# A change to a kernel

A Trainium2 kernel in raw Bass. Each change is traced through the code before it is run; then its result is given, and at the end why.

## The inputs

From the reference program:

~~~python
D_MODEL = 1024
BATCH = 1
SEQ = 512
DEPTH = 2
CHUNK = 64
MEM_LEN = 256
SGU_BLOCK = 128
A_GROUPS = 4
A_WIDTH = D_MODEL // 2
A_GROUP_DIM = A_WIDTH // A_GROUPS
POOL_WINDOWS = (2, 4, 8, 16)
B_WIDTH = D_MODEL // 2
B_GROUP_DIM = B_WIDTH // len(POOL_WINDOWS)
C_WIDTH = D_MODEL
CONV_K = 3
XATTN_HEADS = 4
XATTN_HEAD_DIM = D_MODEL // XATTN_HEADS
D_FF = ((8 * D_MODEL // 3 + 127) // 128) * 128
FFN_CONV_K = 3
LN_EPS = 1e-5
DEEPNORM_ALPHA = (2 * DEPTH) ** 0.25
DEEPNORM_BETA = (8 * DEPTH) ** -0.25
N_EVEN = (DEPTH + 1) // 2
N_ODD = DEPTH // 2
DEPTH_2 = 1
HEAD_DIM = 64
D_RWKV = 512
D_ATT = 512
D_MIX = D_RWKV + D_ATT
N_RWKV_HEADS = D_RWKV // HEAD_DIM
N_ATT_HEADS = D_ATT // HEAD_DIM
LORA_W = 64
LORA_A = 64
N_LEFT_CHUNKS = 8
BAND = (N_LEFT_CHUNKS + 1) * CHUNK
REL_CLIP = 128
N_REL = CHUNK + REL_CLIP
RMS_EPS = 1e-6
GN_EPS = 64e-5
D_SHIFT = 4 * D_RWKV + LORA_W + LORA_A
D_IN = D_SHIFT + 4 * D_ATT
_drawn_inputs = setup_inputs
def setup_inputs(seed=0):
    out = dict(first_inputs(seed))
    for name, value in second_inputs(seed + 1).items():
        if name != "x":
            out[name + "_2"] = value
    return out
def setup_inputs(seed=0):
    import zlib
    import numpy as np
    out = dict(_drawn_inputs(seed))
    spreads = {}
    factors = {'sgu_ln_g': 7.416,
     'sgu_ln_b': 8.0,
     'sgu_b': 2.964,
     'ffn_conv_b': 8.0,
     'b_ada_2': 4.616,
     'w2_2': 5.457,
     'k_k_2': 39.01,
     'k_a_2': 6.187,
     'lnx_g_2': 4.535,
     'lnx_b_2': 26.996,
     'q_norm_g_2': 8.0,
     'k_norm_g_2': 8.0,
     'rel_bias_2': 6.832}
    for name, (base, spread) in spreads.items():
        noise = np.random.default_rng([zlib.crc32(name.encode()), seed]).standard_normal(out[name].shape)
        drawn = base * np.exp(spread * noise) if base else spread * noise
        out[name] = jnp.asarray(drawn.astype(out[name].dtype))
    for name, factor in factors.items():
        out[name] = (out[name] * factor).astype(out[name].dtype)
    return out
~~~

## The kernel

This version passes the check below. Parts that the changes do not touch are left out, as marked.

~~~python
from contextlib import ExitStack
import concourse.bass as bass
from concourse import mybir
F = mybir.dt.float32
FR = mybir.dt.float32r
ALU = mybir.AluOpType
ACT = mybir.ActivationFunctionType
AX = mybir.AxisListType
P = 128
D = 1024
T = 512
DFF = 2816
ALPHA = 4.0 ** 0.25
NR = 4
NH = 5
# ... lines 16 to 27 left out
        self.sem, self.step, self.engine, self.latest = sem, step, engine, latest
        self.counted, self.values, self.n = counted, {}, 0
    def up(self, *names):
        self.n += self.step
        for name in names:
            self.values[name] = self.n
        self.latest[self.engine] = (self.sem, self.n)
        return self.sem, self.step
    def at(self, name):
        return self.sem, 1 if self.counted is None else self.counted[name]
class Banks:
# ... lines 39 to 47 left out
    def tile(self, name):
        return self.tiles[self.place[name]]
    def vacant(self, name):
        old = self.former[name]
        if old is None or self.counted is None:
            return []
        return [self.counted[old]]
    def empties(self, name, sig, *events):
        got = sig.up(*events)
        self.values[name] = (sig.sem, sig.n)
        return got
def build(nc, I, out):
    with ExitStack() as ctx:
        def sb(name, shape, dt=F):
            return ctx.enter_context(nc.sbuf_tensor(name, shape, dt))
        XR = sb("XR", [P, 4, D])
        RAW = [sb(f"RAW{i}", [P, 2, 512]) for i in range(NR)]
        GB = sb("GB", [P, 2048])
# ... lines 66 to 70 left out
        SCR = sb("SCR", [P, 3136])
        CST = sb("CST", [P, 144])
        VEC = sb("VEC", [P, 384])
        SM = sb("SM", [P, 256])
        with ExitStack() as operands:
            XH, XL = [operands.enter_context(nc.sbuf_tensor(name, [P, 8, T], FR)) for name in ("XH", "XL")]
# ... lines 77 to 95 left out
        for engines in (None, nc):
            latest, sigs = {}, {}
            def sig(name, engine, step=1):
                if name not in sigs:
                    sigs[name] = Sig(semaphore(name), step, engine, latest, counted and counted[0][name])
# ... lines 101 to 115 left out
def programs(nc, I, out, sig, ps, latest, XR, XH, XL, RAW, WH, WL, VH, VL, MH, ML, GB, BIG, BIGR, LATE, LATER, LAST, SCR, SCRR, CST,
             VEC, SM, d_x, d_g, d_b, d_rel, d_sum, d_tok):
    ident = CST[:, 0:128]
    invc = CST[:, 128:144]
    nhalf = SM[:, 0:32]
    stats = SM[:, 64:112].rearrange("p (t j s) -> p t j s", t=4, j=2)
    mv = SM[:, 112:120].rearrange("p (t s) -> p t s", s=2)
    vr, rs = SM[:, 120:124], SM[:, 124:128]
# ... lines 124 to 139 left out
        at, got = 0, []
# ... lines 141 to 144 left out
    def w_block(stage, w, c0, n=512, rows=1024):
# ... lines 146 to 148 left out
    def w_columns(stage, w, c0, n, wide=128):
# ... lines 150 to 216 left out
        w_fast(l)
    for name, c0, n in (("k", 512, 512), ("w", 2048, 128), ("r", 0, 512), ("v", 1024, 512), ("aq", 2176, 512),
                        ("ak", 2688, 512), ("g", 1536, 512), ("av", 3200, 512), ("ag", 3712, 512)):
        (w_block if name in ("k", "aq", "ak", "av") else w_columns)(("in2", name), I["w_in_2"][0], c0, n)
    for b in range(2):
        w_block(("out2", b), I["w_out_2"][0], 512 * b)
# ... lines 223 to 229 stand in the diff
        return RAW[raw_of[i]]
    def halves_of(i):
        return WH[half_of[i]], WL[half_of[i]]
    def columns(x, n=128):
        return x[:, :, :].rearrange("p a (b n) -> p (a b) n", n=n)
    w_in = [sig(f"w_in{i}", "dma", 16) for i in range(NR)]
    w_hi, w_lo = sig("w_hi", "A"), sig("w_lo", "V")
    gemm, turn = sig("gemm", "PE"), sig("turn", "PE")
    x_hi, x_lo = sig("x_hi", "A"), sig("x_lo", "V")
# ... lines 239 to 241 left out
    gb_in, mixw_in = sig("gb_in", "dma", 16), sig("mixw_in", "dma", 16)
    rel_in, rel_out, early_in = [sig(n, "dma", 16) for n in ("rel_in", "rel_out", "early_in")]
    ada_in = [sig(f"ada_in{i}", "dma", 16) for i in range(4)]
    kv_out = sig("kv_out", "A")
    start_v = sig("start_v", "V")
    ln_v, ln_g = sig("ln_v", "V"), sig("ln_g", "G")
    mix_pe, mix_a, mix_v, mix_g = sig("mix_pe", "PE"), sig("mix_a", "A"), sig("mix_v", "V"), sig("mix_g", "G")
    xa_pe, xa_a, xa_v = sig("xa_pe", "PE"), sig("xa_a", "A"), sig("xa_v", "V")
    ffn_a, ffn_v = sig("ffn_a", "A"), sig("ffn_v", "V")
    ada_pe, ada_v, ada_g = sig("ada_pe", "PE"), sig("ada_v", "V"), sig("ada_g", "G")
    c_a = sig("c_act", "A")
    sum_in = {name: [sig(f"sum_{name}{g}", "dma", 16) for g in range(2)] for name in ("t1", "t2", "t3", "t4")}
    tok_out, tok_in = sig("tok_out", "dma", 16), [sig(f"tok_in{i}", "dma", 16) for i in range(3)]
    dn_a = sig("dn_a", "A")
    made = {"hi": 0, "lo": 0, "w": 0}
    def hi_to(e, n):
        while made["hi"] < min(n, n_chunks):
            i = made["hi"]
            w = chunks[i][1]
            e.wait_ge(*w_in[raw_of[i]].at(i))
            if before(half_of, i) is not None:
                e.wait_ge(*gemm.at(("used", before(half_of, i))))
            if half_of[i] > 2 and i >= n_out2:
                e.wait_ge(*x_lo.at(("y2", 7)))
            e.activation(halves_of(i)[0][:, :, 0:w], raw(i)[:, :, 0:w], ACT.Copy).then_inc(*w_hi.up(i))
            made["hi"] += 1
    def lo_to(e, n):
        while made["lo"] < min(n, n_chunks):
            i = made["lo"]
            w = chunks[i][1]
            wh, wl = halves_of(i)
            e.wait_ge(*w_hi.at(i))
            e.tensor_tensor(wl[:, :, 0:w], raw(i)[:, :, 0:w], wh[:, :, 0:w].bitcast(F),
                            ALU.subtract).then_inc(*w_lo.up(i))
            made["lo"] += 1
# ... lines 277 to 295 left out
        return e.matmul(o, ll, rh, start=False, stop=stop)
    def xa_x(kt, t):
        return XH[:, kt, 128 * t:128 * t + 128], XL[:, kt, 128 * t:128 * t + 128]
    def gemm_t(e, stage, nm, ntok=T, side=None, ready=None, order=(0, 1, 2, 3)):
        i0 = first[stage]
        bs = [ps.take((stage, m)) for m in range(nm)]
        for c in range(4):
# ... lines 303 to 308 stand in the diff
                        e.wait_ge(*w)
# ... lines 310 to 316 stand in the diff
                    if kt == 7:
                        r.then_inc(*gemm.up((stage, m), *[("used", i)] * (m == nm - 1)))
                    elif m == nm - 1 and k == 1:
                        r.then_inc(*gemm.up(("used", i)))
                if side and m == 1:
                    side()
            if side:
                side()
        ps.back(*[(stage, m) for m in order[:nm]])
    def gemm_c(e, stage, nm, side=None, per=2, each=iter(())):
        for m in range(nm):
            i = first[stage] + m
            wh, wl = [columns(w) for w in halves_of(i)]
            b = ps.take((stage, m))
            e.wait_ge(*w_lo.at(i))
            for w in ps.vacant((stage, m)):
                e.wait_ge(*w)
            for kt in range(8):
                r = mm3(e, b[:, :], wh[:, kt, :], wl[:, kt, :], XH[:, kt, :], XL[:, kt, :], kt == 0, kt == 7)
                if kt == 7:
                    r.then_inc(*gemm.up((stage, m), ("used", i)))
                next(each, None)
                if side and (kt + 1) % (8 // per) == 0:
                    side()
            ps.back((stage, m))
    def keys_pe(e, l, *parts, ready=None):
        for n in parts:
            i = first["kvk", l, n]
            wh, wl = [columns(w) for w in halves_of(i)]
            b = ps.take(("kvk", l, n))
            e.wait_ge(*w_lo.at(i))
            for w in ps.vacant(("kvk", l, n)):
                e.wait_ge(*w)
            for kt in range(8):
                if ready:
                    e.wait_ge(*ready(kt))
                r = mm3(e, b[:, 0:256], wh[:, kt, :], wl[:, kt, :], MH[:, kt, :], ML[:, kt, :], kt == 0, kt == 7)
            r.then_inc(*gemm.up(("kvk", l, n), ("used", i)))
            ps.back(("kvk", l, n))
    def values_pe(e, l, n):
        bs = [ps.take(("kvv", l, n, t)) for t in range(2)]
        for c in range(2):
            i = first["kvv", l, n] + c
            wh, wl = [columns(w, 256) for w in halves_of(i)]
            e.wait_ge(*w_lo.at(i))
            for t in range(2):
                if c == 0:
                    for w in ps.vacant(("kvv", l, n, t)):
                        e.wait_ge(*w)
                ts = slice(128 * t, 128 * t + 128)
                for k in range(4):
                    kt = 4 * c + k
                    r = mm3(e, bs[t][:, 0:256], MH[:, kt, ts], ML[:, kt, ts], wh[:, k, :], wl[:, k, :], kt == 0, kt == 7)
                if c:
                    r.then_inc(*gemm.up(("kvv", l, n, t), *[("used", i)] * t))
                elif t:
                    r.then_inc(*gemm.up(("used", i)))
        ps.back(("kvv", l, n, 0), ("kvv", l, n, 1))
    def keys_act(e, l, *parts):
        for n in parts:
            hi_to(e, first["kvk", l, n] + 1)
            e.wait_ge(*gemm.at(("kvk", l, n)))
            e.activation(KT[:, n, :], ps.tile(("kvk", l, n))[:, 0:256], ACT.Copy).then_inc(
                *ps.empties(("kvk", l, n), kv_out, ("k", l, n)))
    def values_act(e, l, n):
        hi_to(e, first["kvv", l, n] + 2)
        for t in range(2):
            e.wait_ge(*gemm.at(("kvv", l, n, t)))
            e.activation(VT[:, t, 256 * n:256 * n + 256], ps.tile(("kvv", l, n, t))[:, 0:256], ACT.Copy).then_inc(
                *ps.empties(("kvv", l, n, t), kv_out, ("v", l, n, t)))
    def gemm_late(e, stage, nm, turned, order=(0, 1, 2, 3), fill=None):
        i0 = first[stage]
        bs = [ps.take((stage, m)) for m in range(nm)]
        for half in range(2):
            if half and fill:
                fill()
            e.wait_ge(*x_lo.at((turned, 2 * half + 1, 1)))
            cs = slice(256 * half, 256 * half + 256)
            for c in range(4):
                i = i0 + c
                wh, wl = halves_of(i)
                if half == 0:
                    e.wait_ge(*w_lo.at(i))
                for m in range(nm):
# ... lines 401 to 403 left out
                    for k in range(2):
                        kt = 2 * c + k
                        ms = slice(128 * m, 128 * m + 128)
                        r = mm3(e, bs[m][:, cs], wh[:, k, ms], wl[:, k, ms], XH[:, kt, cs], XL[:, kt, cs],
                                kt == 0, kt == 7)
                        if half and kt == 7:
                            r.then_inc(*gemm.up((stage, m), *[("used", i)] * (m == nm - 1)))
                        elif half and m == nm - 1 and k == 1:
                            r.then_inc(*gemm.up(("used", i)))
                if half == 0 and c in (0, 2):
                    t = 2 + c // 2
                    e.wait_ge(*ln_v.at((turned, t)))
                    turn_pe(e, turned, t)
        ps.back(*[(stage, m) for m in order])
    def gemm_n(e, stage, xs, nc4, nt=4, final=None, ready=None, side=None):
        i0 = first[stage]
        bs = [ps.take((stage, t)) for t in range(nt)]
        cut = nc4 - 4 if final else nc4
        def part(c, t):
            i = i0 + c
            wh, wl = halves_of(i)
# ... lines 425 to 429 left out
            for k in range(2):
                kt = 2 * c + k
                if ready and t == 0:
                    e.wait_ge(*ready(kt))
                xh, xl = xs(kt, t)
                r = mm3(e, bs[t][:, :], xh, xl, wh[:, k, :], wl[:, k, :], kt == 0, kt == 2 * nc4 - 1)
            if c == nc4 - 1:
                r.then_inc(*gemm.up((stage, t), *[("used", i)] * (t == nt - 1)))
            elif t == nt - 1:
                r.then_inc(*gemm.up(("used", i)))
# ... lines 440 to 463 left out
    def turn_act(e, n, t, hi=XH, halves=(0, 1)):
        for q in halves:
            e.wait_ge(*turn.at((n, t, q)))
            e.activation(hi[:, 4 * q:4 * q + 4, 128 * t:128 * t + 128], k4(ps.tile((n, t, q))[:, :]),
                         ACT.Copy).then_inc(*x_hi.up((n, t, q)))
    def turn_dve(e, n, t, hi=XH, lo=XL, halves=(0, 1)):
        for q in halves:
            e.wait_ge(*x_hi.at((n, t, q)))
            e.tensor_tensor(lo[:, 4 * q:4 * q + 4, 128 * t:128 * t + 128], k4(ps.tile((n, t, q))[:, :]),
                            hi[:, 4 * q:4 * q + 4, 128 * t:128 * t + 128].bitcast(F),
                            ALU.subtract).then_inc(*ps.empties((n, t, q), x_lo, (n, t, q)))
# ... lines 475 to 485 left out
        keys_pe(e, 0, 0, ready=lambda kt: x_lo.at(("mem", 1, kt // 4)))
# ... lines 487 to 520 left out
        e.activation(ca, cc, ACT.Tanh, scale=0.5).then_inc(*c_a.up("tanh"))
# ... lines 522 to 541 left out
        e.tensor_scalar(ca, ca, 0.5, 0.5, ALU.mult, ALU.add).then_inc(*start_v.up("half"))
# ... lines 543 to 550 left out
        at = {
            "fcw0": I["ffn_conv_w"][0].rearrange("k (m c) -> (k m) c", c=P),
            "fcw1": I["ffn_conv_w"][1].rearrange("k (m c) -> (k m) c", c=P),
            "ccw": I["c_conv_w"][0].rearrange("k (m c) -> (k m) c", c=P),
            "fcb0": wide(I["ffn_conv_b"][0:1]), "fcb1": wide(I["ffn_conv_b"][1:2]),
            "rk": I["r_k_2"][0].rearrange("(a b) c -> a (b c)", b=2),
# ... lines 557 to 596 left out
    def norm_g_dve(e, x, n, t, nstat, g, loaded):
        e.wait_ge(*latest["V"])
        e.bn_aggr(mv[:, t, :], stats[:, t, 0:nstat, :]).then_inc(*ln_v.up((n, t, "aggr")))
        e.wait_ge(*ln_v.at((n, t, "aggr")))
        e.wait_ge(*loaded)
        e.scalar_tensor_tensor(out=x, in0=x, scalar=mv[:, t, 0:1], in1=g, op0=ALU.subtract,
                               op1=ALU.mult).then_inc(*ln_v.up((n, t, "g")))
# ... lines 604 to 912 left out
    def cross_act(e, l, turned):
# ... lines 914 to 931 left out
        def scores(h):
            i = h % 3
            for tp in range(2):
# ... lines 935 to 938 left out
                for t in (2 * tp, 2 * tp + 1):
                    r = e.activation(Pm[i][:, t, :], v[:, t % 2, :], ACT.Exp, scale=0.0625, bias=mx[:, i, t:t + 1],
                                     accum_out=sm[:, i, t:t + 1])
# ... lines 942 to 1031 left out
    mod = SM[:, 148:172]
# ... lines 1033 to 1179 left out
        e.tensor_tensor(hT[:, j, :], gc[i], ps.tile((("up", l, nb), i))[:, :], ALU.mult).then_inc(
            *ps.empties((("up", l, nb), i), ffn_v, ("h", l, j)))
# ... lines 1182 to 1202 left out
        e.tensor_tensor(a21, a21, a22, ALU.subtract).then_inc(*ffn_v.up(("s1", l, k)))
# ... lines 1204 to 1261 left out
    def item_hi(e, l, n):
# ... lines 1263 to 1265 left out
        elif name == "C":
            for a in range(2 * k, 2 * k + pair(k)):
                e.wait_ge(*x_lo.at(("item", l, ITEMS.index(("A", a)))))
        elif RINGED.index(n) < 8:
            e.wait_ge(*gemm.at((("up", l, 10), 3)))
        else:
            e.wait_ge(*gemm.at(("used", first["ffn", l] + item_last(RINGED[RINGED.index(n) - 8]))))
        if name == "A":
            e.wait_ge(*ffn_v.at(("s1", l, k)))
# ... lines 1275 to 1279 left out
        e.activation(item_view(n, item_home(l, n)[0]), item_from(n), ACT.Copy).then_inc(*x_hi.up(("item", l, n)))
    def item_lo(e, l, n):
        e.wait_ge(*x_hi.at(("item", l, n)))
        hi, lo = item_home(l, n)
        e.tensor_tensor(item_view(n, lo), item_from(n), item_view(n, hi).bitcast(F), ALU.subtract).then_inc(
# ... lines 1285 to 1326 left out
    def down_pe(e, l):
# ... lines 1328 to 1334 left out
        def ready(m):
            e.wait_ge(*x_lo.at(("item", l, m)))
        def product(key, m, at, i, k, start, stop):
            wh, wl = halves_of(i)
# ... lines 1339 to 1357 left out
        def part(name, q, u):
            i, m, key = i0 + FAST.index((name, q)), ITEMS.index((name.upper(), q)), ("down", l, {"c": 2, "d": 3, "e": 4}[name], u)
            if u == 0:
                e.wait_ge(*w_lo.at(i))
                ready(m)
            if q == 0:
                ps.take(key)
                for w in ps.vacant(key):
# ... lines 1366 to 1369 left out
            names = [key] * (q == 5) + [("used", i)] * u
            if names:
                r.then_inc(*gemm.up(*names))
        def behind(t):
            if l == 0:
                e.wait_ge(*ln_v.at((n, t)))
# ... lines 1376 to 1390 left out
    def items_at(s):
        got = [s + 8] if s < 14 else []
        got += [ITEMS.index(("C", q)) for q, at in enumerate((2, 6, 10, 13, 16, 18)) if at == s]
        got += [ITEMS.index(("D", q)) for q, at in enumerate((14, 16, 17, 19, 22, 23)) if at == s]
        return got + [ITEMS.index(("E", q)) for q, at in enumerate((24, 26, 28, 29, 30, 31)) if at == s]
    def down_act(e, l):
        n, i0 = ("ffn", l), first["ffn", l]
        limit = n_in2 if l else n_chunks
# ... lines 1399 to 1403 left out
        for s in range(34):
            if s == 20:
                for u in range(2):
                    e.wait_ge(*gemm.at(("down", l, 1, u)))
                    e.activation(U[u], ps.tile(("down", l, 1, u))[:, :], ACT.Copy).then_inc(
                        *ps.empties(("down", l, 1, u), dn_a, ("u", l, u)))
            hi_to(e, min(i0 + s + 1 + NH, limit))
            for m in items_at(s):
                item_hi(e, l, m)
        if l == 0:
# ... lines 1414 to 1429 stand in the diff
        def x(t, j):
            return XR[:, t, 512 * j:512 * j + 512]
        def stats_of(t, j):
            e.bn_stats(stats[:, t, j, :], x(t, j)).then_inc(*ln_v.up((n, t, j, "stats")))
        def scaled(t, j, src):
            return e.scalar_tensor_tensor(out=x(t, j), in0=x(t, j), scalar=ALPHA, in1=src, op0=ALU.mult, op1=ALU.add)
        def add(p, t, j):
            key = ("down", l, p, t % 2)
            e.tensor_tensor(x(t, j), x(t, j), ps.tile(key)[:, :], ALU.add).then_inc(*ps.empties(key, ln_v, (n, t, j)))
            e.wait_ge(*ln_v.at((n, t, j)))
        def row(t):
            u = t % 2
            if t < 2:
                e.wait_ge(*gemm.at(("down", l, 3, u)))
                e.wait_ge(*ln_v.at((n, "x12", u)))
                add(3, t, 1)
                stats_of(t, 1)
            else:
                e.wait_ge(*gemm.at(("down", l, 4, u)))
# ... lines 1449 to 1455 stand in the diff
            item_lo(e, l, m)
        for s in range(34):
            for u in range(2):
                if s == 20:
                    e.wait_ge(*dn_a.at(("u", l, u)))
                    scaled(u, 0, U[u]).then_inc(*ln_v.up((n, "x11", u)))
                if s == 21:
                    e.wait_ge(*gemm.at(("down", l, 6, u)))
                    e.wait_ge(*ln_v.at((n, "x11", u)))
                    e.tensor_tensor(U[u], U[u], ps.tile(("down", l, 6, u))[:, :], ALU.add).then_inc(
                        *ps.empties(("down", l, 6, u), ln_v, (n, "sum", u)))
                if s == 22:
                    e.wait_ge(*ln_v.at((n, "sum", u)))
                    e.wait_ge(*gemm.at(("down", l, 5, u)))
                    e.tensor_tensor(Y[u], ps.tile(("down", l, 5, u))[:, :], U[u], ALU.subtract).then_inc(
                        *ps.empties(("down", l, 5, u), ln_v, (n, "y", u)))
                if s == 23:
                    e.wait_ge(*ln_v.at((n, "y", u)))
                    scaled(u, 1, Y[u]).then_inc(*ln_v.up((n, "x12", u)))
                if s == 24:
                    e.wait_ge(*gemm.at(("down", l, 7, u)))
                    scaled(2 + u, 0, ps.tile(("down", l, 7, u))[:, :]).then_inc(*ln_v.up((n, "ax21", u)))
                if s == 25:
                    scaled(2 + u, 1, Y[u]).then_inc(*ln_v.up((n, "ax22", u)))
                if s == 26:
                    e.wait_ge(*ln_v.at((n, "ax22", u)))
                    e.tensor_tensor(x(2 + u, 1), x(2 + u, 1), ps.tile(("down", l, 7, u))[:, :], ALU.subtract).then_inc(
                        *ps.empties(("down", l, 7, u), ln_v, (n, "x22", u)))
                if s == 27:
                    e.wait_ge(*ln_v.at((n, "ax21", u)))
                    e.tensor_tensor(x(2 + u, 0), x(2 + u, 0), U[u], ALU.add).then_inc(*ln_v.up((n, "x21", u)))
# ... lines 1487 to 1490 left out
                if s == 29:
                    e.wait_ge(*ln_v.at((n, "x22", u)))
                    stats_of(2 + u, 1)
            if s == 30:
                row(0)
            if s == 31:
                row_end(0)
            if s == 32:
                row(1)
            if s == 33:
                row_end(1)
            lo_to(e, min(i0 + s + 1 + NH, limit))
            if s == 1:
                token_sums(e, l, 9)
            if s == 5:
                token_sums(e, l, 10)
# ... lines 1507 to 1524 stand in the diff
        row(2)
        turn_dve(e, n, 1)
        lo_to(e, i0 + 37 + NH)
        row_end(2)
        row(3)
# ... lines 1530 to 1535 stand in the diff
    def square_act(e, t):
        e.wait_ge(*ln_v.at((("ffn", 1), t)))
        if t:
            e.wait_ge(*rms_a.at(("sq", t - 1)))
        e.activation(SCR[:, 0:1024], XR[:, t, :], ACT.Square, accum_out=ss[:, t:t + 1]).then_inc(*rms_a.up(("sq", t)))
# ... lines 1541 to 1546 stand in the diff
        e.wait_ge(*rms_g.at(("ms", t)))
        e.tensor_tensor(rq[:, t:t + 1], ss[:, t:t + 1], nhalf[:, 0:1], ALU.pow).then_inc(*rms_g.up(t))
    def early_pool(e):
        e.wait_ge(*gemm.at(("used", first["ffn", 1] + 3)))
        e.wait_ge(*x_lo.at(("item", 1, ITEMS.index(("D", 3)))))
        e.dma_start(w2a2[0:64, :], I["w2_2"][0]).then_inc(*early_in.up())
        e.dma_start(w2a2[64:128, :], I["a2_2"][0]).then_inc(*early_in.up())
# ... lines 1554 to 1557 left out
    B = [big(2048 * i, 2048) for i in range(6)]
    L = [late(2048 * i, 2048) for i in range(4)]
# ... lines 1560 to 1563 left out
    h_pe, h_a, h_v = sig("h_pe", "PE"), sig("h_a", "A"), sig("h_v", "V")
    p2_pe, p2_a, p2_v, p2_g = sig("p2_pe", "PE"), sig("p2_a", "A"), sig("p2_v", "V"), sig("p2_g", "G")
    at_pe, at_a, at_v, at_g = sig("at_pe", "PE"), sig("at_a", "A"), sig("at_v", "V"), sig("at_g", "G")
# ... lines 1567 to 1569 left out
    hs = [SCR[:, 512 * i:512 * i + 512] for i in range(4)]
    R, K, Vt = v4(B[4]), v4(B[5]), v4(L[0])
    GS = [SCR[:, 1536 + 512 * i:2048 + 512 * i] for i in range(3)]
# ... lines 1573 to 1575 left out
    exch = SCR[:, 2600:2728]
    def bias(h, at, to):
        return flat(VH[3 + h // 4])[:, 256 * (h % 4) + at:256 * (h % 4) + to]
    def h_rows_pe(e):
        e.wait_ge(*early_in.at("early"))
        for m in range(4):
            b = ps.take(("bias", m))
            for w in ps.vacant(("bias", m)):
                e.wait_ge(*w)
            e.matmul(b[:, :], exch, L[3][:, 512 * m:512 * m + 512], start=True, stop=True).then_inc(*p2_pe.up(("bias", m)))
# ... lines 1586 to 1600 stand in the diff
        e.activation(VH[3 + m // 2][:, m % 2, :], ps.tile(("bias", m))[:, :], ACT.Copy).then_inc(
            *ps.empties(("bias", m), p2_a, ("bias", m)))
    def bias_dve(e, m):
        e.wait_ge(*p2_pe.at(("bias", m)))
        e.tensor_copy(VH[3 + m // 2][:, m % 2, :], ps.tile(("bias", m))[:, :]).then_inc(
            *ps.empties(("bias", m), p2_v, ("bias", m)))
# ... lines 1607 to 1624 stand in the diff
            e.tensor_tensor(XL[:, k, :], hs[k % 4], XH[:, k, :].bitcast(F), ALU.subtract).then_inc(*x_lo.up(("h2", k)))
        e.wait_ge(*rel_out.at("rel"))
        e.wait_ge(*rms_v.at("s1"))
        e.wait_ge(*rms_a.at(("xn", 3)))
        for k in range(8):
            if k % 2 == 0:
                e.wait_ge(*h_pe.at(k))
                if k >= 4:
                    e.wait_ge(*x_lo.at(("h2", k - 4)))
                e.tensor_scalar(hs[k % 4], ps.tile(("h", k))[:, :], s1[:, k:k + 1], mod[:, k:k + 1], ALU.mult,
                                ALU.add).then_inc(*ps.empties(("h", k), h_v, k))
            if k:
                low(k - 1)
            if k in (2, 4):
                lo_to(e, n_in2 + 1 + k // 2)
        low(7)
    qTa, kTa = v4(B[4]), v4(L[3])
    xr = XR[:, :, :].rearrange("p a b -> p (a b)")
    PTa = [v4(xr[:, 2048 * i:2048 * i + 2048]) for i in range(2)]
    Sb = [(L[1] if i < 4 else GB)[:, 512 * (i % 4):512 * (i % 4) + 512] for i in range(8)]
    am, asum = SM[:, 132:140], SM[:, 140:148]
    sq = [[B[4][:, 512 * j:512 * j + 512] for j in range(2)], [L[3][:, 512 * j:512 * j + 512] for j in range(2)]]
    ssq = [SM[:, 220:252], SM[:, 96:128]]
    QK = ((qtok, qTa, "qg"), (ktok, kTa, "kg"))
    def halves(h):
        return slice(64 * (h % 2), 64 * (h % 2) + 64)
    def norm_qk_pe(e, i):
        for n in range(12):
            if 7 <= n < 11:
                t = n - 7
                b = ps.take(("qk", i, t))
                for w in ps.vacant(("qk", i, t)):
                    e.wait_ge(*w)
                e.wait_ge(*at_g.at(("n", i, t)))
                for m in range(4):
                    r = e.transpose(b[:, 128 * m:128 * m + 128], QK[i][0][t][:, 128 * m:128 * m + 128], ident)
# ... lines 1661 to 1664 left out
    def norm_qk_act(e, i):
        for n in range(12):
            if n < 4:
                if n >= 2:
                    e.wait_ge(*at_v.at(("sq", i, n - 2)))
# ... lines 1670 to 1673 left out
                e.wait_ge(*p2_a.at(("qkv", i, n)))
                e.activation(sq[i][n % 2], QK[i][0][n], ACT.Square).then_inc(*at_a.up(("sq", i, n)))
            if n == 4:
                e.wait_ge(*at_v.at(("ms", i)))
                e.activation(ssq[i], ssq[i], ACT.Sqrt).then_inc(*at_a.up(("rms", i)))
            yield
    def norm_qk_dve(e, i):
        x, dst, g = QK[i]
        for n in range(12):
            if n < 4:
                e.wait_ge(*at_a.at(("sq", i, n)))
                e.tensor_reduce(ssq[i][:, 8 * n:8 * n + 8], sq[i][n % 2].rearrange("p (h d) -> p h d", h=8), AX.X,
                                ALU.add).then_inc(*at_v.up(("sq", i, n)))
            if n == 3:
                e.wait_ge(*at_v.at(("sq", i, 3)))
                e.tensor_scalar(ssq[i], ssq[i], 1.0 / 64, 1e-6, ALU.mult, ALU.add).then_inc(*at_v.up(("ms", i)))
# ... lines 1690 to 1710 left out
    def att_turns(scores, normed, turned, values):
        ready = []
        for n in range(0, 38, 2):
            for j in ready:
                values(j)
            ready = []
# ... lines 1717 to 1731 left out
    def att_pe_run(e):
# ... lines 1733 to 1756 left out
        def values(j):
# ... lines 1758 to 1761 left out
            e.wait_ge(*p2_a.at(("qkv", 2, 3)))
# ... lines 1763 to 1769 left out
    def att_act_run(e):
        def scores(n):
            i = n % 8
            e.wait_ge(*at_v.at(("max", n)))
            for j, k in enumerate((n, n + 1)):
                s = Sb[k % 8][:, 0:128 * (att_of(k)[1] + 1)]
                e.activation(s, s, ACT.Exp, bias=am[:, i + j:i + j + 1],
                             accum_out=asum[:, i + j:i + j + 1]).then_inc(*at_a.up(("e", k)))
        def turned(k):
# ... lines 1779 to 1782 left out
            e.activation(PTa[h % 2][:, 0:q + 1, 128 * q:128 * q + 128],
                         ps.tile(("ap", k))[:, 0:128 * (q + 1)].rearrange("p (m n) -> p m n", n=128),
                         ACT.Copy).then_inc(*ps.empties(("ap", k), at_a, ("ap", k)))
        yield from att_turns(scores, nothing, turned, nothing)
    def att_dve_run(e):
        def scores(n):
            i = n % 8
            for k in (n, n + 1):
# ... lines 1791 to 1794 left out
                if k < 4:
                    e.wait_ge(*p2_g.at("bias"))
# ... lines 1797 to 1801 left out
                if lo:
                    e.tensor_scalar(s[:, 0:lo], b[:, 0:lo], 0.125, bias(h, 0, 1), ALU.mult, ALU.add).then_inc(*at_v.up())
                e.scalar_tensor_tensor(out=s[:, lo:nk], in0=b[:, lo:nk], scalar=0.125, in1=bias(h, 256 - (nk - lo), 256),
                                       op0=ALU.mult, op1=ALU.add).then_inc(*ps.empties(("as", k), at_v, ("s", k)))
            s2 = (GB if n % 8 >= 4 else L[1]).rearrange("p (k m) -> p k m", k=4)[:, n % 4:n % 4 + 2, 0:128 * (att_of(n)[1] + 1)]
# ... lines 1807 to 1816 left out
        def values(j):
            e.wait_ge(*at_pe.at(("av", j)))
            if j == 0:
                e.wait_ge(*nm_pe.at(0))
                e.tensor_copy(Y0[0], ps.tile(("av", 0))[:, :]).then_inc(*ps.empties(("av", 0), at_v, "pv"))
                return
            e.wait_ge(*p2_v.at(("ag", j)))
            e.scalar_tensor_tensor(out=sga[j], in0=sga[j], scalar=0.5, in1=ps.tile(("av", j))[:, :], op0=ALU.mult,
# ... lines 1825 to 1832 stand in the diff
    MU = {"r": 0, "k": 4, "v": 8, "g": 12, "w": 16}
    omu = SM[:, 64:81]
    HOME = {name: [x[:, m, :] for m in range(4)] for name, x in (("r", R), ("k", K), ("v", Vt))}
    HOME.update({"g": [GS[m % 2] for m in range(4)], "w": [wd]})
    BESIDE = ("r", "v", "aq", "ak", "g", "av", "ag")
    ROWS = ("aq", "ak", "av")
    PER = {"r": 2, "v": 2}
    QKV = {"aq": (0, qtok), "ak": (1, ktok), "av": (2, va)}
    def shift_act(e, name, m):
        j, key = MU[name] + m, (("in2", name), m)
        e.wait_ge(*p2_v.at("omu"))
# ... lines 1844 to 1846 left out
        e.activation(HOME[name][m], ps.tile(key)[:, :], ACT.Copy, scale=omu[:, j:j + 1]).then_inc(
            *p2_a.up(("shift", name, m)))
    def shift_dve(e, name, m):
        o, key = HOME[name][m][:, 1:512], (("in2", name), m)
        e.wait_ge(*p2_a.at(("shift", name, m)))
        e.scalar_tensor_tensor(out=o, in0=ps.tile(key)[:, 0:511], scalar=vec("mu", MU[name] + m), in1=o, op0=ALU.mult,
                               op1=ALU.add).then_inc(*ps.empties(key, p2_v, (name, m)))
# ... lines 1854 to 1864 left out
        return side
    def bank_before(name, c):
        if name not in ROWS and c:
            return name, c - 1
        n = BESIDE.index(name)
        if c == 0 and n and BESIDE[n - 1] not in ROWS:
# ... lines 1871 to 1877 stand in the diff
        next(run)
        for name in BESIDE:
            side = side_of(name, run, norm, late, closing)
            if name in ROWS:
                gemm_n(e, ("in2", name), xa_x, 4, side=side)
            else:
                gemm_c(e, ("in2", name), 4, side, PER.get(name, 4), sums)
    def silu_act(e, m):
        if m:
            e.wait_ge(*p2_v.at(("gated", m - 1)))
        e.wait_ge(*p2_v.at(("g", m)))
        e.activation(GS[2], GS[m % 2], ACT.Tanh, scale=0.5).then_inc(*p2_a.up(("g", m)))
    def silu_dve(e, m):
        e.wait_ge(*p2_a.at(("g", m)))
        e.scalar_tensor_tensor(out=GS[m % 2], in0=GS[2], scalar=1.0, in1=GS[m % 2], op0=ALU.add,
                               op1=ALU.mult).then_inc(*p2_v.up(("gated", m)))
# ... lines 1894 to 1896 left out
    def spill_g_sync(e, m):
        e.wait_ge(*p2_v.at(("gated", m)))
        e.dma_start(d_g[:, 512 * m:512 * m + 512], GS[m % 2]).then_inc(*spg.up(m))
    def bank_act(e, name, m):
        if name == "ag":
            e.wait_ge(*gemm.at((("in2", "ag"), m)))
            e.wait_ge(*st_pe.at(("y", 7)))
            e.activation(sga[m], ps.tile((("in2", "ag"), m))[:, :], ACT.Tanh, scale=0.5).then_inc(*p2_a.up(("ag", m)))
        else:
            shift_act(e, name, m)
    def bank_dve(e, name, m):
        if name == "ag":
            e.wait_ge(*p2_a.at(("ag", m)))
            e.scalar_tensor_tensor(out=sga[m], in0=sga[m], scalar=1.0, in1=ps.tile((("in2", "ag"), m))[:, :], op0=ALU.add,
                                   op1=ALU.mult).then_inc(*ps.empties((("in2", "ag"), m), p2_v, ("ag", m)))
            if m == 0:
                e.wait_ge(*at_v.at("pv"))
                e.wait_ge(*p2_v.at(("ag", 0)))
# ... lines 1915 to 1918 left out
    def row_act(e, name, t):
# ... lines 1920 to 1926 left out
        e.activation(dst[t], ps.tile(key)[:, :], ACT.Copy).then_inc(*ps.empties(key, p2_a, ("qkv", j, t)))
    def dense_act(e, run, norm, late, closing):
        hi_to(e, first["in2", "r"] + 1)
        for m in range(4):
            shift_act(e, "k", m)
        for m in range(4):
            e.wait_ge(*p2_v.at(("k", m)))
            e.activation(X0[:, m, :], K[:, m, :], ACT.Square, scale=kkv[:, m:m + 1]).then_inc(*pr_a.up(("k2", m)))
# ... lines 1935 to 1954 left out
    def dense_dve(e, run, norm, late, closing):
        e.tensor_scalar(omu, VEC[:, vcol["mu"]:vcol["mu"] + 17], -1.0, 1.0, ALU.mult, ALU.add).then_inc(*p2_v.up("omu"))
# ... lines 1957 to 2009 left out
    def prep_pool(e):
        e.wait_ge(*ln_v.at((("ffn", 1), 3)))
        e.dma_start(GB[:, 0:1312], I["cstb"]).then_inc(*cb_in.up("cb"))
        e.wait_ge(*ada_v.at(("mod", 5)))
# ... lines 2014 to 2027 left out
    def prep_pe(e):
# ... lines 2029 to 2041 left out
        e.wait_ge(*p2_a.at("wd"))
# ... lines 2043 to 2063 left out
    def prep_act(e):
# ... lines 2065 to 2070 left out
        for mp in range(2):
# ... lines 2072 to 2074 left out
            for m in (2 * mp, 2 * mp + 1):
                for half, dst in ((0, LW), (1, TA)):
                    e.wait_ge(*pr_pe.at(("lora", m, half)))
                    e.activation(dst[:, m, :], ps.tile(("lora", m, half))[:, :], ACT.Tanh, scale=0.5,
                                 bias=hv[:, 4 * half + m:4 * half + m + 1]).then_inc(
# ... lines 2080 to 2083 left out
        for m in range(4):
            e.wait_ge(*pr_a.at(("lora", m, 1)))
            e.activation(X0[:, m, :], TA[:, m, :], ACT.Identity, scale=hka[:, m:m + 1],
                         bias=oka[:, m:m + 1]).then_inc(*pr_a.up(("x0", m)))
# ... lines 2088 to 2185 left out
                e.tensor_tensor(B[2], B[5], B[2], ALU.mult).then_inc(*pr_v.up("kt"))
# ... lines 2187 to 2200 left out
    NV = [L[2][:, 0:512], L[2][:, 1024:1536], B[5][:, 0:512], B[5][:, 1024:1536]]
# ... lines 2202 to 2215 left out
    def b3(key, at=0, n=4):
# ... lines 2217 to 2231 left out
    def inverse_pe(e, t):
# ... lines 2233 to 2239 left out
        def masked(name, src):
            bs = [bank(name, par) for par in range(2)]
# ... lines 2242 to 2250 left out
        for n in range(turns):
# ... lines 2252 to 2254 left out
            if n == 1:
                bs = [bank("l", par) for par in range(2)]
# ... lines 2257 to 2266 left out
            if 2 <= n < 12 and n % 2 == 0:
                bs = [bank("ix", lv, g) for g in range(2)]
# ... lines 2269 to 2278 left out
            if 2 <= n < 12 and n % 2:
                bs = [bank("t", lv, g) for g in range(2)]
# ... lines 2281 to 2389 left out
    def state_pe(e, t):
# ... lines 2391 to 2396 left out
        for c in (2 * t, 2 * t + 1):
            pp, other = pps[c % 2], pps[1 - c % 2]
            bs = [bank(("w", par), c) for par in range(2)]
# ... lines 2400 to 2411 left out
            for h in (0, 4, 1, 5, 2, 6, 3, 7):
                hs = slice(64 * h, 64 * h + 64)
# ... lines 2414 to 2420 left out
            for m in range(4):
                for x, u, last in ((Kk[t % 2], Vk[:, t, :], False), (Bk[t % 2], Us[c % 2], True)):
                    for par in range(2):
                        hs = slice(128 * m + 64 * par, 128 * m + 64 * par + 64)
# ... lines 2425 to 2427 left out
            for h in (0, 4, 1, 5, 2, 6, 3, 7):
                hs = slice(64 * h, 64 * h + 64)
# ... lines 2430 to 2514 left out
                e.tensor_reduce(gs, NV[t].rearrange("p (h n) -> p h n", n=64), AX.X, ALU.add).then_inc(*nm_v.up(("sq", t)))
# ... lines 2516 to 2566 left out
    def closing_dve(e):
        e.wait_ge(*st_pe.at(("y", 7)))
        e.memset(ones, 1.0).then_inc(*o_v.up())
        for n in range(12):
# ... lines 2571 to 2574 left out
            ts, yT = slice(128 * t, 128 * t + 128), v4(NV[t])
# ... lines 2576 to 2595 left out
    def half_dve(e, m):
        e.wait_ge(*x_hi.at(("y2", 4 + m)))
        e.tensor_tensor(XL[:, 4 + m, :], sga[m], XH[:, 4 + m, :].bitcast(F), ALU.subtract).then_inc(*x_lo.up(("y2", 4 + m)))
    def out_dma(e, t, j):
        cs = slice(512 * j, 512 * j + 512)
        e.wait_ge(*o_v.at((t, j)))
        e.dma_start(rows_out[:, t, cs], xs[t][:, cs]).then_inc(*stored.up((t, j)))
    def out_row_dve(e, t, j):
        key, cs = (("out2", j), t), slice(512 * j, 512 * j + 512)
# ... lines 2605 to 2609 left out
        e.tensor_tensor(x, ps.tile(key)[:, :], gate[:, cs], ALU.mult).then_inc(*ps.empties(key, o_v, (t, j, "gated")))
        e.wait_ge(*back_x.at("x"))
        e.wait_ge(*o_v.at((t, j, "gated")))
        e.tensor_tensor(xs[t][:, cs], xs[t][:, cs], x, ALU.add).then_inc(*o_v.up((t, j)))
# ... lines 2614 to 2692 left out
    def out_part_pe(e, t, c):
        b = ps.tile((("out2", 0), t)) if c else ps.take((("out2", 0), t))
        i = n_out2 + c
        wh, wl = halves_of(i)
        if c == 0:
            for w in ps.vacant((("out2", 0), t)):
                e.wait_ge(*w)
            e.wait_ge(*x_lo.at(("yr", t)))
        if c >= 2:
            e.wait_ge(*x_lo.at(("y2", 2 * c + 1)))
        if t == 0:
            e.wait_ge(*w_lo.at(i))
        for k in range(2):
            kt = 2 * c + k
            xh, xl = xa_x(kt, t)
            r = mm3(e, b[:, :], xh, xl, wh[:, k, :], wl[:, k, :], kt == 0, kt == 7)
        if c == 3:
            r.then_inc(*gemm.up((("out2", 0), t), *[("used", i)] * (t == 3)))
            ps.back((("out2", 0), t))
        elif t == 3:
            r.then_inc(*gemm.up(("used", i)))
# ... lines 2714 to 2727 left out
    def vector(e):
# ... lines 2729 to 2731 left out
        for l in range(2):
            if l:
                c_dve(e, ("ffn", 0))
# ... lines 2735 to 2741 left out
    def scalar(e):
# ... lines 2743 to 2745 left out
        for l in range(2):
            if l:
                c_act(e, ("ffn", 0))
# ... lines 2749 to 2755 left out
    def gpsimd(e):
# ... lines 2757 to 2759 left out
        for l in range(2):
            for name, after, g, b in (("mix", "xa", "ln_xa_g", "ln_xa_b"), ("xa", "ffn", "ln_ffn_g", "ln_ffn_b"),
                                      ("ffn", "mix", "ln_mix_g", "ln_mix_b")):
# ... lines 2763 to 2770 left out
                if name == "ffn":
                    if l == 0:
                        sums_pool(e, 0, 5)
                        sums_pool(e, 1, 0)
                    tokens_pool(e, l)
                    down_pool(e, l)
                if (name, l) == ("ffn", 1):
                    early_pool(e)
# ... lines 2779 to 2785 stand in the diff
                    load_gb(e, (after, k), I[g][k], I[b][k])
                if name == "mix":
                    sums_pool(e, l, 2 + l)
                if name == "xa" and l == 0:
                    sums_pool(e, l, 4)
        second_pool(e)
    def sync(e):
        ahead = NH + NR
# ... lines 2794 to 2798 left out
        for nb in range(1, 11):
            for c in range(4):
                for half in range(2):
# ... lines 2802 to 2806 left out
                    if half == 0:
# ... lines 2808 to 2821 left out
def constants():
# ... lines 2823 to 2828 left out
    def level(row, col, n):
        return (row // (2 * n) == col // (2 * n)) & (row // n % 2 == 1) & (col // n % 2 == 0)
# ... lines 2831 to 2863 left out
~~~

## The check

Each version is built for the chip and then run in the instruction-level simulator with its race detector on. The run must end, and the outputs must be finite and agree with the reference within bounds. A version can fail by a data race, a semaphore race, a deadlock, NaN or inf, wrong values, a read of memory that it has not written, or a refusal by the build. The simulator fills memory that was never written with NaN and refuses most reads of bytes that still belong to an earlier tile.

## Change 1, to the kernel above

~~~diff
--- before.py
+++ after.py
@@ -223,7 +223,7 @@
     n_chunks = len(chunks)
     n_in2, n_out2 = first["in2", "k"], first["out2", 0]
     raw_of = [i % NR for i in range(n_in2)] + [i % 3 for i in range(n_chunks - n_in2)]
-    half_of = [i % NH for i in range(n_in2)] + [i % 3 for i in range(n_out2 - n_in2)] + [0, 1, 2, 0, 1, 3, 4, 2]
+    half_of = [(i + 1) % NH for i in range(n_in2)] + [i % 3 for i in range(n_out2 - n_in2)] + [0, 1, 2, 0, 1, 3, 4, 2]
     def before(places, i):
         return max((j for j in range(i) if places[j] == places[i]), default=None)
     def raw(i):
@@ -303,6 +303,22 @@
             i = i0 + c
             wh, wl = halves_of(i)
             e.wait_ge(*w_lo.at(i))
+            if ready and c == 0:
+                for kt in range(2):
+                    e.wait_ge(*ready(x_hi, kt))
+                    for m in range(nm):
+                        ms = slice(128 * m, 128 * m + 128)
+                        if kt == 0:
+                            for w in ps.vacant((stage, m)):
+                                e.wait_ge(*w)
+                        e.matmul(bs[m][:, 0:ntok], wh[:, kt, ms], XH[:, kt, 0:ntok], start=kt == 0, stop=False)
+                        e.matmul(bs[m][:, 0:ntok], wl[:, kt, ms], XH[:, kt, 0:ntok], start=False, stop=False)
+                    e.wait_ge(*ready(x_lo, kt))
+                    for m in range(nm):
+                        r = e.matmul(bs[m][:, 0:ntok], wh[:, kt, 128 * m:128 * m + 128], XL[:, kt, 0:ntok], start=False,
+                                     stop=False)
+                r.then_inc(*gemm.up(("used", i)))
+                continue
             for m in range(nm):
                 if c == 0:
                     for w in ps.vacant((stage, m)):
@@ -310,7 +326,7 @@
                 for k in range(2):
                     kt = 2 * c + k
                     if ready and m == 0:
-                        e.wait_ge(*ready(kt))
+                        e.wait_ge(*ready(x_lo, kt))
                     ms = slice(128 * m, 128 * m + 128)
                     r = mm3(e, bs[m][:, 0:ntok], wh[:, k, ms], wl[:, k, ms], XH[:, kt, 0:ntok], XL[:, kt, 0:ntok],
                             kt == 0, kt == 7)
@@ -1414,16 +1430,17 @@
             hi_to(e, i0 + 36 + NH)
             rows_ln_act(e, n, i0 + 36)
             return
-        hi_to(e, n_in2)
+        hi_to(e, n_in2 + 1)
         for t in range(3):
             square_act(e, t)
+            if t == 2:
+                bias_act(e, 0)
             xn_act(e, t)
-        bias_act(e, 0)
-        bias_act(e, 1)
-        square_act(e, 3)
-        hi_to(e, n_in2 + 2)
-        xn_act(e, 3)
-        hi_to(e, n_in2 + 3)
+        bias_act(e, 2)
+        bias_act(e, 3)
+        for half in range(2):
+            square_last_act(e, half)
+        xn_last_act(e)
     def down_dve(e, l):
         n, i0 = ("ffn", l), first["ffn", l]
         limit = n_in2 if l else n_chunks
@@ -1449,7 +1466,8 @@
                 e.wait_ge(*ln_v.at((n, "x21", u)))
                 add(4, t, 0)
                 stats_of(t, 0)
-            norm_g_dve(e, XR[:, t, :], n, t, 2, GB[:, 0:1024], gb_in.at(n))
+            if (l, t) != (1, 3):
+                norm_g_dve(e, XR[:, t, :], n, t, 2, GB[:, 0:1024], gb_in.at(n))
         def row_end(t):
             norm_b_dve(e, XR[:, t, :], n, t, GB[:, 1024:2048])
         for m in (4, 5, 6, 7):
@@ -1507,18 +1525,15 @@
             for m in items_at(s):
                 item_lo(e, l, m)
         if l:
-            lo_to(e, n_in2)
+            lo_to(e, n_in2 + 1)
             e.wait_ge(*ada_v.at(("mod", 5)))
             e.scalar_tensor_tensor(out=s1, in0=mod[:, 8:16], scalar=1.0, in1=VEC[:, vcol["ng"]:vcol["ng"] + 8],
                                    op0=ALU.add, op1=ALU.mult).then_inc(*rms_v.up("s1"))
-            for t in range(2, 4):
-                row(t)
-                if t == 3:
-                    bias_dve(e, 2)
-                row_end(t)
-            bias_dve(e, 3)
-            e.wait_ge(*rms_g.at(3))
-            lo_to(e, n_in2 + 1)
+            row(2)
+            row_end(2)
+            row(3)
+            last_row_dve(e, n)
+            xn_last_dve(e)
             return
         lo_to(e, i0 + 36 + NH)
         turn_dve(e, n, 0)
@@ -1530,6 +1545,20 @@
         lo_to(e, i0 + 38 + NH)
         row_end(3)
         lo_to(e, i0 + 39 + NH)
+    def last_row_dve(e, n):
+        x, g, b = XR[:, 3, :], GB[:, 0:1024], GB[:, 1024:2048]
+        e.wait_ge(*latest["V"])
+        e.bn_aggr(mv[:, 3, :], stats[:, 3, 0:2, :]).then_inc(*ln_v.up((n, 3, "aggr")))
+        bias_dve(e, 1)
+        e.wait_ge(*ln_v.at((n, 3, "aggr")))
+        e.scalar_tensor_tensor(out=x, in0=x, scalar=mv[:, 3, 0:1], in1=g, op0=ALU.subtract,
+                               op1=ALU.mult).then_inc(*ln_v.up((n, 3, "g")))
+        e.wait_ge(*ln_v.at((n, 3, "g")))
+        e.wait_ge(*ln_g.at((n, 3)))
+        for half in range(2):
+            cs = slice(512 * half, 512 * half + 512)
+            e.scalar_tensor_tensor(out=x[:, cs], in0=x[:, cs], scalar=rs[:, 3:4], in1=b[:, cs], op0=ALU.mult,
+                                   op1=ALU.add).then_inc(*ln_v.up((n, 3, half), (n, 3)))
     s1, ss, rq = SM[:, 172:180], SM[:, 180:184], SM[:, 184:188]
     xn = big(0, 4096, 4)
     rms_a, rms_v, rms_g = sig("rms_a", "A"), sig("rms_v", "V"), sig("rms_g", "G")
@@ -1541,6 +1570,27 @@
     def xn_act(e, t):
         e.wait_ge(*rms_g.at(t))
         e.activation(xn[:, t, :], XR[:, t, :], ACT.Copy, scale=rq[:, t:t + 1]).then_inc(*rms_a.up(("xn", t)))
+    sqa = SM[:, 252:253]
+    def square_last_act(e, half):
+        cs = slice(512 * half, 512 * half + 512)
+        e.wait_ge(*ln_v.at((("ffn", 1), 3, half)))
+        e.wait_ge(*latest["A"] if half else rms_a.at(("sq", 2)))
+        e.activation(SCR[:, cs], XR[:, 3, cs], ACT.Square, accum_out=ss[:, 3:4] if half else sqa).then_inc(
+            *rms_a.up(("sq", 3, half)))
+    def xn_last_act(e):
+        e.wait_ge(*rms_g.at(3))
+        e.activation(xn[:, 3, 0:256], XR[:, 3, 0:256], ACT.Copy, scale=rq[:, 3:4]).then_inc(*rms_a.up(("xn", 3)))
+    def xn_last_dve(e):
+        e.wait_ge(*rms_g.at(3))
+        e.tensor_scalar(xn[:, 3, 256:1024], XR[:, 3, 256:1024], rq[:, 3:4], None, ALU.mult).then_inc(*rms_v.up(("xn", 3)))
+    def rms_last_pool(e):
+        e.wait_ge(*rms_a.at(("sq", 3, 0)))
+        e.tensor_scalar(sqa, sqa, 1.0 / D, 1e-6, ALU.mult, ALU.add).then_inc(*rms_g.up("ms half"))
+        e.wait_ge(*rms_g.at("ms half"))
+        e.wait_ge(*rms_a.at(("sq", 3, 1)))
+        e.tensor_scalar(ss[:, 3:4], ss[:, 3:4], 1.0 / D, sqa, ALU.mult, ALU.add).then_inc(*rms_g.up(("ms", 3)))
+        e.wait_ge(*rms_g.at(("ms", 3)))
+        e.tensor_tensor(rq[:, 3:4], ss[:, 3:4], nhalf[:, 0:1], ALU.pow).then_inc(*rms_g.up(3))
     def rms_pool(e, t):
         e.wait_ge(*rms_a.at(("sq", t)))
         e.tensor_scalar(ss[:, t:t + 1], ss[:, t:t + 1], 1.0 / D, 1e-6, ALU.mult, ALU.add).then_inc(*rms_g.up(("ms", t)))
@@ -1586,15 +1636,18 @@
         ps.back(*[("bias", m) for m in range(4)])
         for k in range(8):
             ps.take(("h", k))
-        for t in range(4):
-            e.wait_ge(*rms_a.at(("xn", t)))
-            for k in range(8):
-                if t == 0:
-                    for w in ps.vacant(("h", k)):
-                        e.wait_ge(*w)
-                r = e.transpose(ps.tile(("h", k))[:, 128 * t:128 * t + 128], xn[:, t, 128 * k:128 * k + 128], ident)
-                if t == 3:
-                    r.then_inc(*h_pe.up(k))
+        for ks, ts in ((range(4), range(3)), (range(4, 8), range(3)), (range(8), (3,))):
+            for t in ts:
+                e.wait_ge(*rms_a.at(("xn", t)))
+                for k in ks:
+                    if t == 0:
+                        for w in ps.vacant(("h", k)):
+                            e.wait_ge(*w)
+                    if (t, k) == (3, 2):
+                        e.wait_ge(*rms_v.at(("xn", 3)))
+                    r = e.transpose(ps.tile(("h", k))[:, 128 * t:128 * t + 128], xn[:, t, 128 * k:128 * k + 128], ident)
+                    if t == 3:
+                        r.then_inc(*h_pe.up(k))
         ps.back(*[("h", k) for k in range(8)])
     def bias_act(e, m):
         e.wait_ge(*p2_pe.at(("bias", m)))
@@ -1607,18 +1660,19 @@
     def h_rows_act(e):
         e.dma_start(d_x, XR[:, :, :].rearrange("p a b -> p (a b)")).then_inc(*spx.up("x"))
         e.wait_ge(*rms_v.at("s1"))
+        def affine(k):
+            e.wait_ge(*h_pe.at(k))
+            if k >= 4:
+                e.wait_ge(*x_lo.at(("h2", k - 4)))
+            e.activation(hs[k % 4], ps.tile(("h", k))[:, :], ACT.Identity, scale=s1[:, k:k + 1],
+                         bias=mod[:, k:k + 1]).then_inc(*ps.empties(("h", k), h_a, k))
         for k in range(8):
-            h = hs[k % 4]
-            if k % 2:
-                e.wait_ge(*h_pe.at(k))
-                if k >= 4:
-                    e.wait_ge(*x_lo.at(("h2", k - 4)))
-                e.activation(h, ps.tile(("h", k))[:, :], ACT.Identity, scale=s1[:, k:k + 1], bias=mod[:, k:k + 1]).then_inc(
-                    *ps.empties(("h", k), h_a, k))
-                e.wait_ge(*h_a.at(k))
-            else:
-                e.wait_ge(*h_v.at(k))
-            e.activation(XH[:, k, :], h, ACT.Copy).then_inc(*x_hi.up(("h2", k)))
+            if k % 2 == 0:
+                affine(k + 1)
+            e.wait_ge(*(h_a if k % 2 else h_v).at(k))
+            e.activation(XH[:, k, :], hs[k % 4], ACT.Copy).then_inc(*x_hi.up(("h2", k)))
+            if k in (1, 3):
+                hi_to(e, n_in2 + 2 + k // 2)
     def h_rows_dve(e):
         def low(k):
             e.wait_ge(*x_hi.at(("h2", k)))
@@ -1825,8 +1879,8 @@
                                    op1=ALU.mult).then_inc(*ps.empties(("av", j), at_v, ("y", j)))
         yield from att_turns(scores, normed, nothing, values)
     def mask_pool(e):
-        e.wait_ge(*p2_a.at(("bias", 1)))
-        e.wait_ge(*p2_v.at(("bias", 3)))
+        e.wait_ge(*p2_v.at(("bias", 1)))
+        e.wait_ge(*p2_a.at(("bias", 3)))
         for i in range(2):
             e.memset(VH[3 + i][0:64, :, :].rearrange("p a (b k) -> p (a b) k", k=256)[:, :, 192:256],
                      -1e30).then_inc(*p2_g.up("bias"))
@@ -1871,7 +1925,7 @@
             return BESIDE[n - 1], 3
         return None
     def dense_pe(e, run, norm, late, closing):
-        gemm_t(e, ("in2", "k"), 4, ready=lambda kt: x_lo.at(("h2", kt)))
+        gemm_t(e, ("in2", "k"), 4, ready=lambda x, kt: x.at(("h2", kt)))
         gemm_c(e, ("in2", "w"), 1)
         sums = key_sums_pe(e)
         next(sums)
@@ -2779,7 +2833,7 @@
                 for t in range(4):
                     norm_pool(e, (name, l), t)
                     if (name, l) == ("ffn", 1):
-                        rms_pool(e, t)
+                        rms_pool(e, t) if t < 3 else rms_last_pool(e)
                 k = l + (after == "mix")
                 if k < 2:
                     e.wait_ge(*ln_v.at(((name, l), 3)))
~~~

### Trace

1. The hunks in order.
 - `half_of` for chunks below `n_in2` becomes `(i + 1) % NH` (slots of WH/WL).
 - `gemm_t`, with `ready`, gets its own path for chunk 0; `ready` now takes a semaphore and kt.
 - `down_act` tail, l=1: `hi_to(n_in2 + 1)`; `bias_act` 0, 2, 3; row 3 squared in halves.
 - `row`: no `norm_g_dve` at (1, 3).
 - `down_dve` tail, l=1: `lo_to(n_in2 + 1)`, then `last_row_dve` and `xn_last_dve`.
 - New helpers, and `sqa = SM[:, 252:253]`.
 - `h_rows_pe` order; `h_rows_act` order with `hi_to`.
 - `mask_pool` waits; the `dense_pe` lambda; `rms_last_pool`.

2. Slots. Chunk i still reuses the slot of i-5 below `n_in2`. `hi_to` waits `gemm.at(("used", before(half_of, i)))`, computed from the same table, so any shift stays ordered. VH[3] and VH[4] appear to be views of half slots 3 and 4, and the bias writes wait `p2_pe`. The bias matmuls follow every down matmul on PE, and the Trainium skill says that matmuls start and complete in program order. Thus the old slot contents are consumed first. In2 chunks use slots 0, 1, 2 only. Whether a left-out startup line names a slot by number cannot be seen.

3. Can the earlier `hi_to(e, n_in2 + 1)` deadlock? It precedes `square_act(e, 0)`. GpSimd runs `norm_pool(t)` and then `rms_pool(t)`, so `norm_pool(1)` stands behind `rms_wait sq 0`, that is, behind ScalarE's first square. VectorE's `row_end(1)` at s=33 comes before that trip's `lo_to` and presumably needs `norm_pool(1)`. At s=32 VectorE has reached `lo_to(i0 + 38)`, so chunks through i0+37. If chunk `n_in2` needed a use of i0+38 or i0+39, a cycle would close.

4. Numbers for that. In the l=0 tail the prefetch runs to `i0 + 39 + NH`, one chunk per step, which suggests 40 down chunks: `n_in2` = i0+40. Slot 0's last holder is j with (j+1) a multiple of 5. If `n_in2` is 4 mod 5, j = `n_in2` - 5 = i0+35, and the ring simply continues into slots 0, 1, 2. Remainders 2 and 3 give i0+37 and i0+36, converted by s=32, though their uses on PE may come later. Remainders 0 and 1 would close the cycle. The chunk list is left out, so the remainder is not on the page; a shift by one makes sense as aligning the ring at this boundary, though intent proves nothing.

5. RAW: `raw_of[n_in2]` is 0, last held by a multiple of 4. If `n_in2` is a multiple of 4, as blocks of four chunks suggest, that is i0+36, converted at s=31. The load's own waits in `sync` are left out. PE reaching chunk i0+35 needs items, whose last entry in `items_at` is s=31, before the blocked trip. On the printed lines no cycle is established.

6. VectorE then runs `lo_to(n_in2 + 1)`, needing `w_hi`, which ScalarE signals before its squares. `row(2)` and `row(3)` need only PE results. No wait goes backwards.

7. `last_row_dve`. `latest["V"]` covers the stats of (3, 0). The dropped `loaded` wait was met on VectorE by rows 0 to 2, with the same `gb_in.at(n)`. The mean subtraction waits "aggr"; the scaling waits "g" and `ln_g`. Both halves name (n, 3); `up` overwrites, so (n, 3) means half 1, and `prep_pool`'s DMA into GB waits for the whole row.

8. `bias_dve(e, 1)` sits between "aggr" and the mean subtraction and waits `p2_pe`. Could bias 1's bank wait for row 3? Row 3's `empties` is issued before it. `bias_act(0)` stands before `xn_act(2)`; VectorE's row 3 does not need xn 2. GpSimd's `rms_pool(2)` needs sq 2, issued before `bias_act(0)`. Closed.

9. Squares. Half 0 waits sq 2, so its SCR write is ordered; half 1 waits `latest["A"]`, the half 0 event. Each writes its own accumulator, `sqa` then `ss[:, 3:4]`. `rms_last_pool` forms sqa/1024 + 1e-6, waits for it, then ss/1024 + sqa: the full mean plus one epsilon. Column 252 lies just past `ssq[0]`, 220:252, and inside SM's 256; other users among left-out lines cannot be seen.

10. xn row 3: ScalarE writes columns 0:256, VectorE 256:1024, both after `rms_g.at(3)`, which follows both row halves. PE waits `rms_a` xn 3 for k = 0, 1 (columns 0:256) and at (3, 2) `rms_v` xn 3, value 2 after "s1". That fits the split exactly. `rms_g.at(3)`, removed from `down_dve`, reappears in `xn_last_dve`.

11. `h_rows_pe`: k 0-3 with t 0-2, k 4-7 with t 0-2, then t=3 for all. Every k meets `vacant` at t=0 and each `h_pe` event falls at t=3 in k order. Vacancies of h may wait on bias 2 and 3; ScalarE copies those without needing h. These are fp32 transposes into disjoint columns, and nothing accumulates, so a later one clearing bits leaves the data.

12. `h_rows_act`: affine(1), XH 0, XH 1, `hi_to(n_in2+2)`; affine(3), XH 2, XH 3, `hi_to(n_in2+3)`; affine(5) waits low(1). VectorE at k=2: affine 2, low(1), `lo_to(n_in2+2)`; at k=4: affine 4, low(3), `lo_to(n_in2+3)`. Low(1) needs XH 1, issued before affine(3); low(3) needs XH 3, before affine(5), and XH 4 needs VectorE's affine 4, which waits low(0). Is hs[3] safe to write early? affine(3) waits `h_pe` 3, behind all squares. hs[1] at affine(5) waits low(1), itself after XH 1. The A-queue DMA of XR follows ScalarE's waits on all four rows.

13. `gemm_t` chunk 0: the trip kt=0 waits x_hi 0 and the four vacancies, starts each bank, adds wl·XH, then after x_lo 0 adds wh·XL; kt=1 repeats without start. That is the three terms of `mm3`. The last matmul marks "used" once; c=1..3 go on with start false since kt>0. The vacancies are early h banks, emptied by affines that do not need this product. c=3 needs chunk `n_in2`+3, supplied by `dense_act`'s first line.

14. `mask_pool`: `p2_v` bias 1 covers VectorE's tile; `p2_a` bias 3 follows 0 and 2 on ScalarE's counter. All four are covered before the memset.

15. Weighing: no printed line shows a fault. The riskiest spot is the early conversion of chunk `n_in2` ahead of the first square, safe when slot 0 was last held by i0+35; a hang is the main alternative. The riskiest new access, the split xn row, is closed by `e.wait_ge(*rms_v.at(("xn", 3)))`. The forecast is a pass.

Verdict before the run: it passes the check (chance of passing: 77 in 100).

### Result

The version deadlocked.

~~~text
DeadlockException: Deadlock detected!
simulate(): machine quiescent with 47 timeline(s) still parked — deadlock:
  core 0 I-13699: parked on SemWait { wait: SyncWait { sync_type: semaphore, id: 129, ant_name: Some("ln_v"), wait_mode: sem_ge_imm, wait_value: Some(212), wait_reg: None }, receive_overhead_ns: 7 }
  core 0 I-16516: parked on SemWait { wait: SyncWait { sync_type: semaphore, id: 129, ant_name: Some("ln_v"), wait_mode: sem_ge_imm, wait_value: Some(212), wait_reg: None }, receive_overhead_ns: 4 }
  core 0 I-17641: parked on SemWait { wait: SyncWait { sync_type: semaphore, id: 129, ant_name: Some("ln_v"), wait_mode: sem_ge_imm, wait_value: Some(210), wait_reg: None }, receive_overhead_ns: 35 }
  core 0 I-18509: parked on SemWait { wait: SyncWait { sync_type: semaphore, id: 105, ant_name: Some("w_lo"), wait_mode: sem_ge_imm, wait_value: Some(286), wait_reg: None }, receive_overhead_ns: 0 }
[cut]
~~~

## Trying a fix

Two timelines await `ln_v` 212, one awaits 210 and one `w_lo` 286; the list is cut. `add(4, 3, 0)` signals `(n, 3, 0)` and waits for that name. The change's `ln_v.up((n, 3, half), (n, 3))` reuses the name for half 0, and the later value overwrites the earlier. From the sum the events run sum, stats, "aggr", "g", half 0. If half 0 is 212, "aggr" is 210. So VectorE parks inside `add` on its own later 212, `square_last_act` parks on 212, and `norm_pool` likely on 210. The `w_lo` 286 wait is likely a weight load behind them. A repair can give the halves names of their own. Renaming them at the producer and in `square_last_act` leaves the shared `add` alone. No other printed new name collides.

~~~diff
--- before.py
+++ after.py
@@ -1559,5 +1559,5 @@
             cs = slice(512 * half, 512 * half + 512)
             e.scalar_tensor_tensor(out=x[:, cs], in0=x[:, cs], scalar=rs[:, 3:4], in1=b[:, cs], op0=ALU.mult,
-                                   op1=ALU.add).then_inc(*ln_v.up((n, 3, half), (n, 3)))
+                                   op1=ALU.add).then_inc(*ln_v.up((n, 3, "half", half), (n, 3)))
     s1, ss, rq = SM[:, 172:180], SM[:, 180:184], SM[:, 184:188]
     xn = big(0, 4096, 4)
@@ -1574,5 +1574,5 @@
     def square_last_act(e, half):
         cs = slice(512 * half, 512 * half + 512)
-        e.wait_ge(*ln_v.at((("ffn", 1), 3, half)))
+        e.wait_ge(*ln_v.at((("ffn", 1), 3, "half", half)))
         e.wait_ge(*latest["A"] if half else rms_a.at(("sq", 2)))
         e.activation(SCR[:, cs], XR[:, 3, cs], ACT.Square, accum_out=ss[:, 3:4] if half else sqa).then_inc(
~~~

`add` then waits for the sum it has just signalled, VectorE reaches "aggr" and both halves, and ScalarE and GpSimd follow. Event counts stay the same, and `(n, 3)` still means half 1. Parking at row 3 also shows that the early conversion of chunk `n_in2` did not hang. What remains unrun is the code behind this point, such as column 252 of SM, the split row, the rest of the new transpose order and chunk 0 of `gemm_t`. These read as ordered, so a pass is likely. Chance of passing: 87 in 100.

The patched version passed the check.

The patched version passed, so the check bears out the name collision; it was not run on a chip. The patch cures the fault: `add` gets back the count of its own sum, and `square_last_act` still starts on each half. It gives up no overlap and no part of the change. The readings of `norm_pool` and of `w_lo` 286 as a weight load were guesses at left-out lines, marked likely, and the pass does not test them.

## Why change 1 failed

On one semaphore each event name holds one count, and the last increment under it wins. That comes from the code: `up` does `self.values[name] = self.n`, and in the second build pass `at` reads `self.counted[name]`. Before the change, the printed lines recorded `(n, 3, 0)` on `ln_v` only in `add`, so its wait met its own increment. A chip would hang too: the wait value is in the program, and the Trainium skill gives the Vector engine one in-order queue.

The trace in hindsight. Step 6 went wrong: "`row(2)` and `row(3)` need only PE results. No wait goes backwards." It did not expand `add`, whose last line is a VectorE wait on an `ln_v` event of its own. Step 7 came nearest: it saw that "`up` overwrites" and applied this to `(n, 3)`, but never asked who else writes `(n, 3, 0)`. Substituting t = 3 and j = 0 into `*ps.empties(key, ln_v, (n, t, j))` shows the collision; half 1 meets no such name in the printed `row`, since `add(3, t, 1)` runs only for t < 2.

Step 8 relied on the `empties` of row 3 coming first; it does, but VectorE stops at the next wait and never reaches `bias_dve(e, 1)`. Step 15's "no printed line shows a fault" was false, since both lines that record `(n, 3, 0)` are printed. It put the hang risk on the early chunk conversion. The patched version keeps that line, `hi_to(e, n_in2 + 1)`, and passes, so it was no fault in this check.

To carry over. Where events are looked up by name and the last increment under a name wins, expand every new event tuple with its numbers and compare it with the tuples already used on that semaphore, helpers included: a repeat moves earlier waits to a later count.
